# A change to a kernel

A Trainium2 kernel in raw Bass. Each change is traced through the code before it is run; then its result is given, and at the end why.

## The inputs

From the reference program:

~~~python
D_MODEL = 1024
BATCH = 1
SEQ = 256
DEPTH = 2
HEAD_DIM = 64
EPS = 1e-6
N_BRANCH = 3
CONV_WIDTH = D_MODEL
CONV_KERNEL = 31
RET_HEADS = 4
RET_QK_DIM = D_MODEL // RET_HEADS
RET_V_DIM = 2 * RET_QK_DIM
RET_CHUNK = 128
RET_THETA = 10000.0
ATTN_HEADS = D_MODEL // HEAD_DIM
ATTN_KV_HEADS = 4
ATTN_WINDOW = 128
ATTN_BLOCK = 128
ROPE_THETA = 500000.0
ROPE_DIM = HEAD_DIM // 4
IN_SPLITS = (
    2 * CONV_WIDTH,
    CONV_WIDTH,
    RET_HEADS * RET_QK_DIM,
    RET_HEADS * RET_QK_DIM,
    RET_HEADS * RET_V_DIM,
    RET_HEADS * RET_V_DIM,
    ATTN_HEADS * HEAD_DIM,
    ATTN_KV_HEADS * HEAD_DIM,
    ATTN_KV_HEADS * HEAD_DIM,
    ATTN_HEADS * HEAD_DIM,
    N_BRANCH * D_MODEL,
)
IN_WIDTH = sum(IN_SPLITS)
D_MIX = D_MODEL
N_Q_HEADS = 8
N_KV_HEADS = 2
GQA_GROUP = N_Q_HEADS // N_KV_HEADS
D_ATTN = N_Q_HEADS * HEAD_DIM
D_KV = N_KV_HEADS * HEAD_DIM
WINDOW = 128
ATT_BLOCK = 128
N_BUCKETS = 32
MAX_DISTANCE = 128
D_CONV = D_MIX // 4
CONV_WIDTH_2 = 3
def setup_inputs(seed=0):
    out = dict(first_inputs(seed))
    for name, value in second_inputs(seed + 1).items():
        if name != "x":
            out[name + "_2"] = value
    return out
def setup_inputs(seed=0):
    import zlib
    import numpy as np
    out = dict(_drawn_inputs(seed))
    spreads = {}
    factors = {'conv_b': 4.766,
     'conv_ln_g': 7.603,
     'conv_ln_b': 8.0,
     'q_norm_g': 8.0,
     'k_norm_g': 8.0,
     'attn_sink': 8.0,
     'norm1_g_2': 6.029,
     'norm2_g_2': 8.0,
     'q_norm_g_2': 8.0,
     'k_norm_g_2': 8.0,
     'attn_sink_2': 22.073,
     'sgu_b_2': 8.0,
     'out_norm_g_2': 6.944}
    for name, (base, spread) in spreads.items():
        noise = np.random.default_rng([zlib.crc32(name.encode()), seed]).standard_normal(out[name].shape)
        drawn = base * np.exp(spread * noise) if base else spread * noise
        out[name] = __import__('jax').numpy.asarray(drawn.astype(out[name].dtype))
    for name, factor in factors.items():
        out[name] = (out[name] * factor).astype(out[name].dtype)
    return out
~~~

## The kernel

This version passes the check below. Parts that the changes do not touch are left out, as marked.

~~~python
import numpy as np
from contextlib import ExitStack
import concourse.bass as bass
from concourse import mybir
F32 = mybir.dt.float32
F32R = mybir.dt.float32r
U32 = mybir.dt.uint32
ACT = mybir.ActivationFunctionType
ALU = mybir.AluOpType
AX = mybir.AxisListType
P = 128
DEPTH = 2
D = 1024
# ... lines 14 to 24 left out
class Plan:
    def __init__(self):
        self.steps, self.units, self.slots = [], 0, 0
    def add(self, name, kind, j=0, units=0, slots=0):
        self.steps.append(dict(name=name, kind=kind, j=j, u=self.units, nu=units, n=self.slots, ns=slots))
# ... lines 30 to 83 left out
            pl.add(name, "A", c, 2, 2)
        pl.add("attn_values", "T", pair, slots=1)
    pl.add("attn_act", "T")
    for c in range(2):
        half_units("w_attn_out", CH * c)
        pl.add("out2", "A", c, 2, 2)
    pl.add("decays", "T")
    def rgate(c):
        half_units("w_in", RG + CH * c)
        pl.add("rgate", "A", c, 2, 2)
    rgate(0)
    pl.add("ret_scores", "T", 0)
    rgate(1)
    pl.add("ret_values", "T", 0, slots=2)
    pl.add("ret_scores", "T", 1)
    rgate(2)
    pl.add("ret_out", "T", 0)
    pl.add("ret_values", "T", 1, slots=2)
    pl.add("ret_scores", "T", 2)
    rgate(3)
    pl.add("ret_out", "T", 1)
    pl.add("ret_values", "T", 2, slots=2)
    pl.add("ret_scores", "T", 3)
    for c in range(2):
        half_units("w_in", GL + 1024 + CH * c)
        pl.add("g1", "A", c, 2, 2)
    pl.add("ret_out", "T", 2)
    pl.add("ret_values", "T", 3, slots=2)
    pl.add("ret_out", "T", 3)
    for c in range(2):
        half_units("w_ret_out", CH * c, (0, 1024))
        pl.add("out1", "A", c, 4, 2)
    pl.add("merge_act", "T")
    for c in range(2):
        half_units("w_out", CH * c)
        pl.add("final", "A", c, 2, 2)
    assert len(src) == pl.units
    return pl, src
PLAN1, SRC1 = plan_first()
U1 = PLAN1.units
class Steps:
    def __init__(self, engine, sem):
        self.engine, self.sem, self.n = engine, sem, 0
    def step(self, ins):
        ins.then_inc(self.sem, 1)
        self.n += 1
        return self.n
    def wait(self, n=None):
        self.engine.wait_ge(self.sem, self.n if n is None else n)
    def link(self, ins):
        self.step(ins)
        self.wait()
def arena(nc, base):
    at = [base]
    def place(name, shape, dtype=F32, offset=None):
        size = 4
        for s in shape[1:]:
            size *= s
        if offset is None:
            offset = at[0]
            at[0] += (size + 31) // 32 * 32
        return nc.alloc_sbuf_tensor_at(name, shape, dtype, offset=offset)
    place.at = at
    return place
def fp32_pieces(w_hi, w_lo, x_hi, x_lo):
    return ((w_hi, x_hi), (w_hi, x_lo), (w_lo, x_hi))
CONSTS = dict(ident=128, cosr=256, sinr=256, mask=512, pos=512, neg=512, cosa=16, sina=16, iota=128, caus=128)
def const_offsets():
    at, out = 0, {}
    for k, n in CONSTS.items():
        out[k] = (at, n)
        at += n
    return out, at
COFF, CN = const_offsets()
P1 = dict(norm_g=8, dw=8 * TAPS, db=8, ln_g=8, ln_b=8, qg=64, kg=64, sink=16, decay=8)
def offsets(table):
    at, out = 0, {}
    for k, n in table.items():
        out[k] = (at, n)
        at += n
# ... lines 164 to 170 stand in the diff
def first_layer(nc, env, l, inp):
    x_dram = env["xd"]
    pb = arena(nc, env["base1"])
    Xr = pb("f_x", [P, NT, D])
    ada, c_row = Xr[:, 0, :], Xr[:, 1, :]
    n1 = COFF["iota"][0]
    CO = pb("f_const", [P, n1])
    PA = pb("f_par", [P, P1N])
    BG = pb("f_bgate", [P, D])
    con = {k: CO[:, a:a + n] for k, (a, n) in COFF.items() if a < n1}
    par = {k: PA[:, a:a + n] for k, (a, n) in P1OFF.items()}
    h_hi, h_lo = env["h_hi"], env["h_lo"]
    NRAW, NW = 2, 3
    raw = pb("f_raw", [P, NRAW, UNIT])
    w_hi = pb("f_whi", [P, NW, UNIT], F32R)
    w_lo = pb("f_wlo", [P, NW, UNIT], F32R)
    a_hi = pb("f_ahi", [P, KT, T], F32R)
    a_lo = pb("f_alo", [P, KT, T], F32R)
    ones = pb("f_ones", [P, P], offset=pb.at[0])
    merged = pb("f_merged", [P, NT, D])
    tg = pb("f_tg", [P, NT, D])
    tmp = pb("f_tmp", [P, 4, CH])
    stat = pb("f_stat", [P, 288 + HALF_MOD])
    minus_half = pb("f_mhalf", [P, 8])
    rt = pb("f_rt", [P, 2, P])
    conv_at = pb.at[0]
    VW = T + 2 * PADC
    vpad = pb("f_vpad", [P, KT, VW])
    cy = pb("f_cy", [P, KT, T])
    cg = pb("f_cg", [P, KT, T])
    rv = pb("f_rv", [P, NT, 2048], offset=conv_at)
    pt = pb("f_pt", [P, 2, CH], offset=conv_at + 16384)
    attn_at = pb.at[0]
    qT = pb("f_qT", [P, KT, T])
    kT = pb("f_kT", [P, 4, T])
    av = pb("f_av", [P, NT, T])
    ag = pb("f_ag", [P, NT, D])
    rg = pb("f_rg", [P, NT, 2048], offset=attn_at)
    rqT = pb("f_rqT", [P, KT, T])
    rkT = pb("f_rkT", [P, KT, T])
    assert pb.at[0] <= nc.sbuf_usable_end, (pb.at[0], nc.sbuf_usable_end)
    dec = pb("f_dec", [P, 2, CH], offset=conv_at + 16384)
    rog = pb("f_rog", [P, NT, CH], offset=conv_at + 20480)
    tmpx = tmp[:, :, :].rearrange("p (t a) n -> p t (a n)", t=NT)
    rtw = rt[:, :, :].rearrange("p a n -> p (a n)")
    tmpx8 = tmp[:, :, :].rearrange("p a (b n) -> p (a b) n", b=2)
    sm = tmp[:, :, :].rearrange("p (t a) n -> p t (a n)", t=2)
    qn = rqT[:, :, :].rearrange("p (t j b) n -> p t j (b n)", t=NT, j=2)
    kd = rkT[:, 0:4, :].rearrange("p (t b) n -> p t (b n)", t=NT)
    SS, RS, ASS, ARS, NMX, SUM, ES, RDEN, MV, RRS, BST, NSINK, MOD = (
        stat[:, a:b] for a, b in ((0, 2), (2, 4), (8, 56), (56, 104), (104, 136), (136, 168), (168, 200), (168, 200),
                                  (200, 216), (216, 224), (224, 272), (272, 288), (288, 288 + HALF_MOD)))
    with ExitStack() as cx:
        psA = cx.enter_context(nc.psum_tensor("f_psA", [P, 4, CH], F32))
        psS = cx.enter_context(nc.psum_tensor("f_psS", [P, 4, CH], F32))
        names = """in_x in_par in_bg raw0 raw1 hi_ready lo_ready unit_done acc_read small_ready small_read
            dve_step pool_step const_ready par_ready x_sq x_rstd x_norm h_hi_ready tanh_ready g_t
            a_sq a_ss a_rstd a_qn act_hi act_lo conv_y conv_sq conv_sd conv_u conv_t conv_p
            s_ready s_masked s_negmax s_exp s_sink pt_ready pt_read o_ready m_add
            decay_exp dec_arg dec_ready ro_ready r_var r_rstd r_og m_done x_done out_x in_crow in_ada ada_done out_mod""".split()
        S = {n: cx.enter_context(nc.semaphore("f_" + n)) for n in names}
        raw_in = [S["raw0"], S["raw1"]]
        steps = PLAN1.steps
        unit_step = {}
        for s in steps:
            for u in range(s["u"], s["u"] + s["nu"]):
                unit_step[u] = s
        by = {(s["name"], s["j"]): s for s in steps}
        small, m = {}, 0
        for name, count in (("norm", 4), ("tq0", 2), ("tq1", 2), ("tk", 2), ("conv", 2)):
            small[name] = m
            m += count
        m_attention = m
        small_after = {}
        for name, count in (("attn_act", 4), ("rs0", 1), ("rs1", 1), ("ro0", 2), ("rs2", 1), ("ro1", 2), ("rs3", 1), ("ro2", 2), ("ro3", 2),
                            ("merge_act", 4)):
            small_after[name] = m
            m += count
        small.update(small_after)
        def done(name, j=0):
            s = by[(name, j)]
            return s["u"] + s["nu"]
        def bias_of(branch):
            return inp["bgate"][bass.ds(l * 3 + branch, 1), :, :].rearrange("o p n -> p (o n)")
        with nc.Block() as block:
            @block.sync
            def _(sp):
                sp.dma_start(Xr[:, :, :], x_dram).then_inc(S["in_x"], 16)
                sp.dma_start(CO[:, :], inp["consts"][:, 0:n1]).then_inc(S["in_par"], 16)
                sp.dma_start(PA[:, :], inp["par1"][bass.ds(l, 1), :, :].rearrange("o p n -> p (o n)")).then_inc(S["in_par"], 16)
                def load(u, k):
                    src = inp["ws1"][bass.ds(l * U1 + u, 1), :, :].rearrange("o p n -> p (o n)")
                    sp.dma_start(raw[:, k, :], src).then_inc(raw_in[k], 16)
                sp.dma_start(BG[:, :], bias_of(0)).then_inc(S["in_bg"], 16)
                for k in range(NRAW):
                    load(k, k)
                for u in range(NRAW, U1):
# ... lines 268 to 274 stand in the diff
                        sp.dma_start(ada, inp["ada"][bass.ds(l * HALF_MOD + a, 1), :, :].rearrange("o p n -> p (o n)")).then_inc(S["in_ada"], 16)
                    sp.wait_ge(S["lo_ready"], u + 1 - NRAW)
                    load(u, u % NRAW)
                sp.wait_ge(S["ada_done"], HALF_MOD)
                sp.dma_start(inp["mod_cols"][bass.ds(l, 1), :, :].rearrange("o p n -> p (o n)"), MOD).then_inc(S["out_mod"], 16)
                sp.dma_start(Xr[:, :, :], x_dram).then_inc(S["in_x"], 16)
                sp.wait_ge(S["out_mod"], 16)
                sp.wait_ge(S["x_done"], 4)
                sp.dma_start(x_dram, Xr[:, :, :]).then_inc(S["out_x"], 16)
                sp.wait_ge(S["out_x"], 16)
            @block.tensor
            def _(pe):
                ident = con["ident"]
                pe.wait_ge(S["in_par"], 32)
                def small_bank(i):
                    if i >= 4:
                        pe.wait_ge(S["small_read"], i - 3)
                    return psS[:, i % 4, :]
                def transposes(first, src, waits=None):
                    for b in range(4):
                        bank = small_bank(first + b)
                        if waits:
                            waits(b)
                        for kk in range(2):
                            for t in range(NT):
                                c = 2 * b + kk
                                last = nc.tensor.transpose(bank[:, kk * T + t * P:kk * T + (t + 1) * P],
                                                           src[:, t, c * P:(c + 1) * P], ident)
                        last.then_inc(S["small_ready"], 1)
                pe.wait_ge(S["x_norm"], 2)
                transposes(small["norm"], tmpx)
                pe.wait_ge(S["small_read"], small["norm"] + 4)
                for s in steps:
                    name, kind, j, n = s["name"], s["kind"], s["j"], s["n"]
                    if s["ns"] and n + s["ns"] > 4 and kind != "T":
                        pe.wait_ge(S["acc_read"], n + s["ns"] - 4)
                    if kind == "B":
                        u = s["u"]
                        pe.wait_ge(S["lo_ready"], u + 1)
                        wh, wl = w_hi[:, u % NW, :], w_lo[:, u % NW, :]
                        for f in range(2):
                            for kt in range(KT):
                                c = kt * 256 + f * P
                                for i, (w, x) in enumerate(fp32_pieces(wh, wl, h_hi, h_lo)):
                                    last = nc.tensor.matmul(psA[:, n % 4, f * T:(f + 1) * T], w[:, c:c + P], x[:, kt, :],
                                                            start=kt == 0 and i == 0, stop=kt == KT - 1 and i == 2)
                        last.then_inc(S["unit_done"], 1)
                    elif kind == "A":
                        if name == "out0":
                            pe.wait_ge(S["act_lo"], 1)
                        elif name == "out2":
                            pe.wait_ge(S["small_read"], small["attn_act"] + 4)
                        elif name == "out1":
                            pe.wait_ge(S["small_read"], small["ro3"] + 2)
                        elif name == "final":
                            pe.wait_ge(S["small_read"], small["merge_act"] + 4)
                        own = name in ("out0", "out2", "final")
                        for v in range(s["nu"]):
                            u = s["u"] + v
                            pe.wait_ge(S["lo_ready"], u + 1)
                            wh, wl = w_hi[:, u % NW, :], w_lo[:, u % NW, :]
                            xh, xl = (a_hi, a_lo) if own or (name == "out1" and v < 2) else (h_hi, h_lo)
                            for t in range(NT):
                                for k in range(4):
                                    kt = (4 * v + k) % KT
                                    ts_ = slice(t * P, (t + 1) * P)
                                    for i, (x, w) in enumerate(fp32_pieces(xh, xl, wh, wl)):
                                        last = nc.tensor.matmul(psA[:, (n + t) % 4, :], x[:, kt, ts_],
                                                                w[:, k * CH:(k + 1) * CH],
                                                                start=v == 0 and k == 0 and i == 0,
                                                                stop=v == s["nu"] - 1 and k == 3 and i == 2)
                            last.then_inc(S["unit_done"], 1)
                    elif name == "tq":
                        for b in range(2):
                            bank = small_bank(small[f"tq{j}"] + b)
                            pe.wait_ge(S["a_qn"], NT * (j + 1))
                            for kk in range(2):
                                for t in range(NT):
                                    c = 2 * b + kk
                                    last = nc.tensor.transpose(bank[:, kk * T + t * P:kk * T + (t + 1) * P],
# ... lines 355 to 449 left out
            def _(act):
# ... lines 451 to 470 left out
                for t in range(NT):
                    nc.scalar.activation(tg[:, t, :], Xr[:, t, :], ACT.Square, accum_out=SS[:, t:t + 1]).then_inc(S["x_sq"], 1)
# ... lines 473 to 480 left out
                for s in steps:
                    name, j, n = s["name"], s["j"], s["n"]
                    if s["nu"]:
                        heads(s["u"] + s["nu"] + 1)
                        if name in ("glu_b", "cgate", "agate", "rgate", "aq", "akv"):
                            act.wait_ge(S["unit_done"], s["u"] + s["nu"])
# ... lines 487 to 510 left out
                        nc.scalar.activation(tmpx8, cy[:, :, :], ACT.Square).then_inc(S["conv_sq"], 1)
                    elif name == "conv_scale":
                        act.wait_ge(S["small_read"], small["conv"] + 2)
                        nc.scalar.activation(rtw, rtw, ACT.Sqrt).then_inc(S["conv_sd"], 1)
                        act.wait_ge(S["conv_u"], 1)
                        nc.scalar.activation(tmpx8, cy[:, :, :], ACT.Tanh, scale=0.5).then_inc(S["conv_t"], 1)
                        act.wait_ge(S["conv_p"], 1)
                        nc.scalar.activation(a_hi[:, :, :], cy[:, :, :], ACT.Copy, scale=0.25).then_inc(S["act_hi"], 1)
                    elif name in ("tq", "tk"):
                        m = small[f"tq{j}" if name == "tq" else "tk"]
                        dst = qT if name == "tq" else kT
                        for b in range(2):
                            act.wait_ge(S["small_read"], m + b)
                            act.wait_ge(S["small_ready"], m + b + 1)
                            k = (4 * j if name == "tq" else 0) + 2 * b
                            nc.scalar.activation(dst[:, k:k + 2, :].rearrange("p a n -> p (a n)"), psS[:, (m + b) % 4, :], ACT.Copy).then_inc(S["small_read"], 1)
                    elif name == "rv":
                        act.wait_ge(S["unit_done"], s["u"] + s["nu"])
                        act.wait_ge(S["act_lo"], 1)
                        for t in range(NT):
                            act.wait_ge(S["acc_read"], n + t)
                            nc.scalar.activation(rv[:, t, j * CH:(j + 1) * CH], psA[:, (n + t) % 4, :], ACT.Copy).then_inc(S["acc_read"], 1)
                    elif name == "attn_start":
                        def exps(p):
                            act.wait_ge(S["s_negmax"], p + 1)
                            for i in range(4):
                                row = sm[:, p % 2, i * T:(i + 1) * T]
                                c = 4 * p + i
                                ins = nc.scalar.activation(row, row, ACT.Exp, bias=NMX[:, c:c + 1], accum_out=SUM[:, c:c + 1])
                            ins.then_inc(S["s_exp"], 1)
                            for hh in range(2):
                                c = 4 * p + 2 * hh
                                ins = nc.scalar.activation(ES[:, c:c + 2], NMX[:, c:c + 2], ACT.Exp,
                                                           bias=par["sink"][:, 2 * p + hh:2 * p + hh + 1])
                            ins.then_inc(S["s_sink"], 1)
                        exps(0)
                    elif name == "attn_probs":
                        act.wait_ge(S["pt_ready"], j + 1)
                        if j:
                            act.wait_ge(S["o_ready"], j)
                        for hh in range(2):
                            nc.scalar.activation(pt[:, hh, :], psS[:, 2 + hh, :], ACT.Copy).then_inc(S["pt_read"], 1)
                        if j < 7:
                            exps(j + 1)
                    elif name == "attn_act":
                        cast_heads(small["attn_act"], a_hi, 4)
                    elif name == "merge_act":
                        cast_heads(small["merge_act"], a_hi, 4)
                    elif name == "decays":
                        def decay(h):
                            act.wait_ge(S["dec_arg"], h + 1)
                            nc.scalar.activation(dec[:, h % 2, :], dec[:, h % 2, :], ACT.Exp).then_inc(S["dec_ready"], 1)
                        decay(0)
                        decay(1)
                    elif name == "ret_values" and j < 2:
                        decay(j + 2)
                    elif name == "ret_out":
                        cast_heads(small[f"ro{j}"], (a_hi if j < 2 else h_hi)[:, 4 * (j % 2):4 * (j % 2) + 4, :], 2)
            @block.gpsimd
            def _(pool):
                own = Steps(pool, S["pool_step"])
                def rstd(dst, src, width, scale, done):
                    own.link(nc.gpsimd.tensor_scalar(dst, src, scale, EPS, ALU.mult, ALU.add))
                    nc.gpsimd.tensor_tensor(dst, dst, minus_half[:, 0:width], ALU.pow).then_inc(done, 1)
                own.step(nc.gpsimd.memset(minus_half[:, :], -0.5))
                nc.gpsimd.memset(ones[:, :], 1.0 / D).then_inc(S["const_ready"], 1)
                nc.gpsimd.memset(vpad[:, :, 0:PADC], 0.0).then_inc(S["const_ready"], 1)
                nc.gpsimd.memset(vpad[:, :, PADC + T:VW], 0.0).then_inc(S["const_ready"], 1)
                own.wait()
                pool.wait_ge(S["x_sq"], NT)
                rstd(RS, SS, NT, 1.0 / D, S["x_rstd"])
                for i in range(6):
                    pool.wait_ge(S["a_ss"], i + 1)
                    w = 8 if i < 4 else 4
                    rstd(ARS[:, 8 * i:8 * i + w], ASS[:, 8 * i:8 * i + w], w, 1.0 / 64, S["a_rstd"])
                for h in range(4):
                    pool.wait_ge(S["r_var"], h + 1)
                    rstd(RRS[:, 2 * h:2 * h + 2], MV[:, 4 * h:4 * h + 4].rearrange("p (t k) -> p t k", k=2)[:, :, 1], 2, 1.0, S["r_rstd"])
            @block.vector
            def _(dve):
# ... lines 591 to 596 stand in the diff
                        dve.wait_ge(S["hi_ready"], u + 1)
# ... lines 598 to 603 stand in the diff
                        casts[0] += 1
                        dve.wait_ge(S["act_hi"], casts[0])
                        V.scalar_tensor_tensor(dst_lo[:, 2 * b:2 * b + 2, :].rearrange("p a n -> p (a n)"), psS[:, (first + b) % 4, :], 0.5,
                                               dst_hi[:, 2 * b:2 * b + 2, :].rearrange("p a n -> p (a n)").bitcast(F32),
                                               ALU.mult, ALU.subtract).then_inc(S["small_read"], 1)
                dve.wait_ge(S["in_par"], 32)
                own.step(V.tensor_scalar(par["dw"], par["dw"], 0.5, None, ALU.mult))
                own.step(V.tensor_scalar(par["qg"], par["qg"], 0.125, None, ALU.mult))
                own.step(V.tensor_scalar(NSINK, par["sink"], -1.0, None, ALU.mult))
                dve.wait_ge(S["decay_exp"], 1)
                own.step(V.tensor_scalar(par["decay"], par["decay"], -1.0, None, ALU.mult))
                dve.wait_ge(S["x_rstd"], 1)
                dve.wait_ge(S["in_x"], 16)
                for t in range(NT):
                    V.tensor_scalar(tmpx[:, t, :], Xr[:, t, :], RS[:, t:t + 1], None, ALU.mult).then_inc(S["x_norm"], 1)
                rests(0)
                for kt in range(KT):
                    dve.wait_ge(S["h_hi_ready"], kt - kt % 2 + 2)
                    ins = V.scalar_tensor_tensor(h_lo[:, kt, :], psS[:, (small["norm"] + kt // 2) % 4, (kt % 2) * T:(kt % 2 + 1) * T],
                                                 par["norm_g"][:, kt:kt + 1], h_hi[:, kt, :].bitcast(F32), ALU.mult, ALU.subtract)
                    ins.then_inc(S["small_read"], 1) if kt % 2 else own.step(ins)
                taps_total = KT * TAPS
                tap_done = {}
                tap_next = [0]
                def taps(upto):
                    for i in range(tap_next[0], min(upto, taps_total)):
                        pair, r = divmod(i, 2 * TAPS)
                        k, f = divmod(r, 2)
                        ft = 2 * pair + f
                        w = par["dw"][:, ft * TAPS + k:ft * TAPS + k + 1]
                        v = vpad[:, ft, k:k + T]
                        if k == 0:
                            if f == 0:
                                dve.wait_ge(S["const_ready"], 3)
                                dve.wait_ge(S["acc_read"], by[("glu_a", pair)]["n"] + 1)
                            ins = V.tensor_scalar(cy[:, ft, :], v, w, par["db"][:, ft:ft + 1], ALU.mult, ALU.add)
                        else:
                            own.wait(tap_done[i - 2])
                            ins = V.scalar_tensor_tensor(cy[:, ft, :], v, w, cy[:, ft, :], ALU.mult, ALU.add)
                        if i == taps_total - 1:
                            ins.then_inc(S["conv_y"], 1)
                        else:
                            tap_done[i] = own.step(ins)
                    tap_next[0] = max(tap_next[0], min(upto, taps_total))
                u_tap0, u_tap1 = by[("glu_b", 1)]["u"], by[("conv_mean", 0)]["u"]
                bc8 = lambda ap: ap.rearrange("p (o n) -> p o n", o=1).to_broadcast([P, KT, T])
                def rotate_heads(x, t, heads_):
                    cos = con["cosa"][:, 8 * t:8 * t + 8].rearrange("p (a b n) -> p a b n", a=1, b=1).to_broadcast([P, heads_, 2, 8])
                    sin = con["sina"][:, 8 * t:8 * t + 8].rearrange("p (a b n) -> p a b n", a=1, b=1).to_broadcast([P, heads_, 2, 8])
                    xs = x[:, :, 0:16].rearrange("p h (b n) -> p h b n", b=2)
                    w = heads_ * 16
                    m1 = rt[:, 0, 0:w].rearrange("p (h b n) -> p h b n", h=heads_, b=2)
                    m2 = rt[:, 1, 0:w].rearrange("p (h b n) -> p h b n", h=heads_, b=2)
                    own.step(V.tensor_tensor(m1, xs, cos, ALU.mult))
# ... lines 658 to 677 stand in the diff
                        dve.wait_ge(S["tanh_ready"], tanh_at[n - 1] + 1)
                        for f in range(2):
                            V.scalar_tensor_tensor(vpad[:, 2 * j + f, PADC:PADC + T], tmp[:, tanh_at[n - 1] % 4, f * T:(f + 1) * T], 1.0,
                                                   A[0][:, f * T:(f + 1) * T], ALU.add, ALU.mult).then_inc(S["acc_read"], 1)
                    elif name == "cgate":
                        dve.wait_ge(S["tanh_ready"], tanh_at[n] + 1)
                        V.scalar_tensor_tensor(cg[:, 2 * j:2 * j + 2, :].rearrange("p a n -> p (a n)"), tmp[:, tanh_at[n] % 4, :], 1.0,
                                               A[0], ALU.add, ALU.mult).then_inc(S["acc_read"], 1)
                    elif name in ("agate", "rgate"):
                        dst = ag if name == "agate" else rg
                        for t in range(NT):
                            q = tanh_at[n + t]
                            dve.wait_ge(S["tanh_ready"], q + 1)
                            V.scalar_tensor_tensor(dst[:, t, j * CH:(j + 1) * CH], tmp[:, q % 4, :], 1.0, A[t],
                                                   ALU.add, ALU.mult).then_inc(S["acc_read"], 1)
                    elif name in ("aq", "akv"):
                        nh = 8 if name == "aq" else 4
                        for t in range(NT):
                            dve.wait_ge(S["a_sq"], asq + 1)
                            sq = tg[:, (asq % 4) // 2, (asq % 2) * CH:(asq % 2) * CH + nh * 64].rearrange("p (h n) -> p h n", n=64)
                            V.tensor_reduce(ASS[:, 8 * asq:8 * asq + nh], sq, AX.X, ALU.add).then_inc(S["a_ss"], 1)
                            asq += 1
                        for t in range(NT):
                            i = asq - NT + t
                            gain = (par["qg"] if nh == 8 else par["kg"]).rearrange("p (h n) -> p h n", h=1).to_broadcast([P, nh, 64])
                            if nh == 8:
                                x = qn[:, t, j, :].rearrange("p (h n) -> p h n", n=64)
                            else:
                                kx = kd[:, t, :].rearrange("p (h c n) -> p h c n", c=2, n=64)
                                x = kx[:, :, 0, :]
                                own.step(V.tensor_copy(av[:, t, :], A[t][:, 256:512]))
                            dve.wait_ge(S["a_rstd"], i + 1)
                            r = ARS[:, 8 * i:8 * i + nh].rearrange("p (h n) -> p h n", n=1).to_broadcast([P, nh, 64])
                            V.tensor_tensor(x, A[t][:, 0:nh * 64].rearrange("p (h n) -> p h n", n=64), r, ALU.mult).then_inc(S["acc_read"], 1)
                            dve.wait_ge(S["acc_read"], n + t + 1)
                            own.link(V.tensor_tensor(x, x, gain, ALU.mult))
                            ins = rotate_heads(x, t, nh)
                            if nh == 8:
                                ins.then_inc(S["a_qn"], 1)
                            else:
                                own.link(ins)
                                V.tensor_copy(kx[:, :, 1, :], x).then_inc(S["a_qn"], 1)
                    elif name in ("rq", "rk"):
                        dst = rqT if name == "rq" else rkT
                        cos = con["cosr"].rearrange("p (a n) -> p a n", a=1).to_broadcast([P, 2, T])
                        sin = con["sinr"].rearrange("p (a n) -> p a n", a=1).to_broadcast([P, 2, T])
                        x = A[0].rearrange("p (a n) -> p a n", a=2)
                        i = 0 if name == "rq" else 1
                        m1 = tg[:, i, 0:CH].rearrange("p (a n) -> p a n", a=2)
                        m2 = tg[:, i, CH:D].rearrange("p (a n) -> p a n", a=2)
                        own.step(V.tensor_tensor(m1, x, cos, ALU.mult))
                        V.tensor_tensor(m2, x, sin, ALU.mult).then_inc(S["acc_read"], 1)
                        dve.wait_ge(S["acc_read"], n + 1)
                        if (name, j) == ("rq", 0):
                            dve.wait_ge(S["small_ready"], small["tk"] + 2)
                        own.step(V.tensor_tensor(dst[:, 2 * j, :], m1[:, 0, :], m2[:, 1, :], ALU.subtract))
                        own.step(V.tensor_tensor(dst[:, 2 * j + 1, :], m1[:, 1, :], m2[:, 0, :], ALU.add))
                    elif name in ("g0", "g1", "g2"):
                        if j == 0:
                            bgs += 1
                            dve.wait_ge(S["in_bg"], 16 * bgs)
                            own.wait()
                        for t in range(NT):
                            V.tensor_tensor(tg[:, t, j * CH:(j + 1) * CH], A[t], BG[:, j * CH:(j + 1) * CH], ALU.add).then_inc(S["acc_read"], 1)
                    elif name in ("out0", "out1", "out2"):
                        for t in range(NT):
                            g = tg[:, t, j * CH:(j + 1) * CH]
                            m = merged[:, t, j * CH:(j + 1) * CH]
                            dve.wait_ge(S["g_t"], {"out0": 4, "out2": 8, "out1": 12}[name])
                            if name == "out0":
                                V.scalar_tensor_tensor(m, g, 1.0, A[t], ALU.add, ALU.mult).then_inc(S["acc_read"], 1)
                                continue
                            w = tmp[:, 2 + t, :]
                            V.scalar_tensor_tensor(w, g, 1.0, A[t], ALU.add, ALU.mult).then_inc(S["acc_read"], 1)
                            dve.wait_ge(S["acc_read"], n + t + 1)
                            V.tensor_tensor(m, m, w, ALU.add).then_inc(S["m_add" if name == "out2" else "m_done"], 1)
                    elif name == "conv_mean":
                        taps(taps_total)
                    elif name == "conv_centre":
                        dve.wait_ge(S["conv_y"], 1)
# ... lines 758 to 853 left out
                    if s["nu"] and u_tap0 <= s["u"] < u_tap1:
                        known = 2 * TAPS * (j + 1 if name == "glu_a" else j if name == "glu_b" else 4)
                        taps(min(known, taps_total * (s["u"] + s["nu"] - u_tap0) // (u_tap1 - u_tap0)))
# ... lines 857 to 896 left out
MODS = 48
def prepare(nc, env, inp):
# ... lines 899 to 906 left out
    with ExitStack() as cx:
        psb = cx.enter_context(nc.psum_tensor("p_psb", [P, H2, CH], F32))
        names = "in_c in_rel x_copied c_tanh_ready c_sum c_ready neg_row bias_mm bias_rows bias_out c_out".split()
        S = {n: cx.enter_context(nc.semaphore("p_" + n)) for n in names}
        with nc.Block() as block:
# ... lines 912 to 918 left out
            def _(act):
# ... lines 920 to 925 left out
                act.dma_start(inp["c_row"], c_act[:, :]).then_inc(S["c_out"], 16)
# ... lines 927 to 949 left out
def second_mixer(nc, env, l, inp):
# ... lines 951 to 997 left out
    with ExitStack() as cx:
# ... lines 999 to 1005 left out
        S = {n: cx.enter_context(nc.semaphore("s_" + n)) for n in names}
# ... lines 1007 to 1015 left out
        with nc.Block() as block:
# ... lines 1017 to 1161 left out
            def _(act):
# ... lines 1163 to 1177 left out
                for t in range(NT):
                    nc.scalar.activation(g1[:, :], Xr[:, t, :], ACT.Square, accum_out=SS[:, t:t + 1]).then_inc(S["x_sq"], 1)
# ... lines 1180 to 1184 left out
                for s in steps:
                    name, j, n = s["name"], s["j"], s["n"]
                    if s["nu"]:
                        heads(s["u"] + s["nu"] + 1)
                    if name in ("q", "kvsu"):
                        act.wait_ge(S["unit_done"], s["u"] + s["nu"])
# ... lines 1191 to 1194 left out
                    elif name == "mix":
# ... lines 1196 to 1201 left out
                        def exps(p):
                            act.wait_ge(S["s_negmax"], p + 1)
                            for t in range(NT):
                                for hh in range(2):
                                    row = sm[:, p % 2, hh * 384:hh * 384 + P] if t == 0 else sm[:, p % 2, hh * 384 + P:hh * 384 + 384]
                                    c = 4 * p + 2 * t + hh
                                    ins = nc.scalar.activation(row, row, ACT.Exp, bias=NMX[:, c:c + 1], accum_out=SUM[:, c:c + 1])
# ... lines 1209 to 1226 left out
                        for t in range(NT):
                            nc.scalar.activation(tmp[:, 2 + t, 0:256], ys[:, t, :], ACT.Square, accum_out=YSS[:, 2 + t:3 + t]).then_inc(S["y_sq"], 1)
                        act.wait_ge(S["acc_read"], n_heads + 4)
                        for t in range(NT):
                            nc.scalar.activation(tmp[:, t, :], ya[:, t, :], ACT.Square, accum_out=YSS[:, t:t + 1]).then_inc(S["y_sq"], 1)
# ... lines 1232 to 1237 left out
                    elif name == "norm2":
                        act.wait_ge(S["x_done"], 4)
                        for t in range(NT):
                            nc.scalar.activation(g1[:, :], Xr[:, t, :], ACT.Square, accum_out=SS2[:, t:t + 1]).then_inc(S["x_sq"], 1)
# ... lines 1242 to 1269 left out
            def _(dve):
# ... lines 1271 to 1314 left out
                for s in steps:
                    name, j, n = s["name"], s["j"], s["n"]
                    if s["nu"]:
                        rests(s["u"] + s["nu"] + 1)
                        dve.wait_ge(S["unit_done"], s["u"] + s["nu"])
# ... lines 1320 to 1472 left out
def peer(nc, env, l, inp):
# ... lines 1474 to 1495 left out
    c_row = pb("e_crow", [P, D], offset=B_at)
    ada = [pb("e_ada0", [P, D], offset=B_at + 4096), pb("e_ada1", [P, D], offset=hot_at + 6144)]
# ... lines 1498 to 1518 left out
    with ExitStack() as cx:
        ps = cx.enter_context(nc.psum_tensor("e_ps", [P, 8, CH], F32))
        names = """in_const in_keys raw0 raw1 raw2 in_x out_x hi_ready lo_pool lo_dve unit_done psd_read score_mm sc_copied
            dve_step t_sub t_exp iv_ready picks_mm picks_copied hot1_ready hot2_ready hot1_act dist_ready neg_ready w_mm w_read_dve w_read_act
            staged_mult weighted g_hi_ready g_lo_ready gate_mm gate_ready prod_done x_done in_crow in_ada ada_done out_mod""".split()
        S = {n: cx.enter_context(nc.semaphore("e_" + n)) for n in names}
# ... lines 1525 to 1534 left out
        with nc.Block() as block:
            @block.sync
            def _(sp):
# ... lines 1538 to 1551 left out
                for i in range(RING, NU):
                    if i == ADA_UNIT:
                        sp.wait_ge(S["staged_mult"], 1)
                        sp.dma_start(c_row[:, :], inp["c_row"]).then_inc(S["in_crow"], 16)
                    a = next_mod(i)
                    if a is not None:
                        if a >= 2:
                            sp.wait_ge(S["ada_done"], a - 1)
                        sp.dma_start(ada[a % 2][:, :], inp["ada"][MODS + a, :, :]).then_inc(S["in_ada"], 16)
# ... lines 1561 to 1564 left out
                sp.wait_ge(S["ada_done"], MODS)
# ... lines 1566 to 1578 left out
            def _(pe):
# ... lines 1580 to 1637 left out
                for g in range(GROUPS):
                    gates(g)
                    n = staged_after(g)
                    if n is not None:
# ... lines 1642 to 1653 left out
            def _(act):
# ... lines 1655 to 1717 left out
                for g in range(GROUPS):
# ... lines 1719 to 1722 left out
                    if n is not None:
# ... lines 1724 to 1744 left out
            def _(dve):
# ... lines 1746 to 1814 left out
                def modulation(i):
                    a = next_mod(i)
                    if a is not None:
                        if a == 0:
                            dve.wait_ge(S["in_crow"], 16)
                        dve.wait_ge(S["in_ada"], 16 * (a + 1))
                        V.scalar_tensor_tensor(ada[a % 2][:, :], ada[a % 2][:, :], 1.0, c_row[:, :], ALU.mult, ALU.mult,
                                               accum_out=modn[:, a:a + 1]).then_inc(S["ada_done"], 1)
# ... lines 1823 to 1846 left out
                for g in range(GROUPS):
# ... lines 1848 to 1851 left out
                    if n is not None:
# ... lines 1853 to 1855 left out
                for g in range(GROUPS - 4, GROUPS):
                    n = staged_after(g)
                    if n is not None:
# ... lines 1859 to 1864 left out
                for n in range(first, ND):
                    weigh(n)
                    rest(n + RING)
                    modulation(n - 2)
# ... lines 1869 to 1871 left out
                for x in range(NE):
# ... lines 1873 to 1875 left out
                    modulation(ND + x - 2)
# ... lines 1877 to 1941 left out
def second_arrays(c_2, rel_bias_2, w_ada_2, b_ada_2, norm1_g_2, norm2_g_2, w_in_2, q_norm_g_2, k_norm_g_2, attn_sink_2,
# ... lines 1943 to 1947 left out
    ada = np.empty((DEPTH * MODS, P, D), f)
    par = np.empty((DEPTH, P, P2N), f)
    for l in range(DEPTH):
        for u, (w, r0, c0, layout) in enumerate(SRC2):
            ws2[l * U2 + u] = unit_array(weights[w][l], r0, c0, layout)
        ada[l * MODS:(l + 1) * MODS] = w_ada_2[l].T.reshape(MODS, P, D)
# ... lines 1954 to 1967 left out
    return dict(c=np.tile(c_2[0], (P, 1)),
                rel=rel_bias_2, pick=pick, ada=ada, par2=par, ws2=ws2,
# ... lines 1970 to 1975 left out
def kernel(x, norm_g, w_in, b_gate, conv_dw, conv_b, conv_ln_g, conv_ln_b, ret_decay, q_norm_g, k_norm_g, attn_sink,
# ... lines 1977 to 1988 left out
    inp = {name: nc.dram_tensor(name, a.shape, mybir.dt.from_np(a.dtype), kind="ExternalInput").ap() for name, a in arrays.items()}
    inp["bias_rows"] = nc.dram_tensor("bias_rows", (P, H2, BIAS_N), F32, kind="Internal").ap()
    inp["c_row"] = nc.dram_tensor("c_row", (P, D), F32, kind="Internal").ap()
    inp["mod_cols"] = nc.dram_tensor("mod_cols", (2 * DEPTH, P, HALF_MOD), F32, kind="Internal").ap()
    inp["out"] = nc.dram_tensor("out", (P, NT, D), F32, kind="ExternalOutput").ap()
# ... lines 1994 to 1996 left out
~~~

## The check

Each version is built for the chip and then run in the instruction-level simulator with its race detector on. The run must end, and the outputs must be finite and agree with the reference within bounds. A version can fail by a data race, a semaphore race, a deadlock, NaN or inf, wrong values, a read of memory that it has not written, or a refusal by the build. The simulator fills memory that was never written with NaN and refuses most reads of bytes that still belong to an earlier tile. The race detector takes semaphore waits and drains, with what follows from them, as order. Queue order serves between TensorE's matmuls and transposes, except in the row-tile case below; on another engine it does not order a compute instruction's write after an earlier compute instruction's read, whatever the distance. It also counts as data races, when nothing orders them, two engines on one PSUM bank and 32-partition quadrant, reads included; two matmuls from different row tiles of one tiling mode into one bank and quadrant; and two Pool instructions in which different Q7 cores both read or both write the same 16 partitions, the cores being counted from each operand's start partition. A wait on an engine's compute instruction covers its earlier compute instructions. Most reads of SBUF or PSUM bytes last written under another tensor's name are refused, padding included.

## Change 1, to the kernel above

~~~diff
--- before.py
+++ after.py
@@ -164,7 +164,7 @@
     return out, at
 P1OFF, P1N = offsets(P1)
 HALF_MOD = 24
-ADA_FROM = 4
+ADA_FROM = 28
 def ada_tile(u):
     a, r = divmod(u - ADA_FROM, 2)
     return a if r == 0 and 0 <= a < HALF_MOD else None
@@ -268,7 +268,7 @@
                     if u == ADA_FROM:
                         sp.wait_ge(S["x_norm"], NT)
                         sp.dma_start(c_row, inp["c_row"]).then_inc(S["in_crow"], 16)
-                    a = ada_tile(u - 4)
+                    a = ada_tile(u)
                     if a is not None:
                         if a:
                             sp.wait_ge(S["ada_done"], a)
@@ -591,6 +591,13 @@
                 own = Steps(dve, S["dve_step"])
                 V = nc.vector
                 converted = [0]
+                def modulation(u):
+                    a = ada_tile(u)
+                    if a is not None:
+                        if a == 0:
+                            dve.wait_ge(S["in_crow"], 16)
+                        dve.wait_ge(S["in_ada"], 16 * (a + 1))
+                        V.scalar_tensor_tensor(ada, ada, 1.0, c_row, ALU.mult, ALU.mult, accum_out=MOD[:, a:a + 1]).then_inc(S["ada_done"], 1)
                 def rests(upto):
                     while converted[0] <= min(upto, U1 - 1):
                         u = converted[0]
@@ -598,6 +605,7 @@
                         V.tensor_tensor(w_lo[:, u % NW, :], raw[:, u % NRAW, :], w_hi[:, u % NW, :].bitcast(F32),
                                         ALU.subtract).then_inc(S["lo_ready"], 1)
                         converted[0] += 1
+                        modulation(u)
                 casts = [1]
                 def cast_rests(first, dst_hi, dst_lo, banks):
                     for b in range(banks):
@@ -658,20 +666,11 @@
                     own.link(V.tensor_tensor(m2, xs, sin, ALU.mult))
                     own.step(V.tensor_tensor(xs[:, :, 0, :], m1[:, :, 0, :], m2[:, :, 1, :], ALU.subtract))
                     return V.tensor_tensor(xs[:, :, 1, :], m1[:, :, 1, :], m2[:, :, 0, :], ALU.add)
-                def modulations(u):
-                    a = ada_tile(u)
-                    if a is not None:
-                        if a == 0:
-                            dve.wait_ge(S["in_crow"], 16)
-                        dve.wait_ge(S["in_ada"], 16 * (a + 1))
-                        V.scalar_tensor_tensor(ada, ada, 1.0, c_row, ALU.mult, ALU.mult, accum_out=MOD[:, a:a + 1]).then_inc(S["ada_done"], 1)
                 asq, aqn, gts, bgs = 0, 0, 0, 0
                 for s in steps:
                     name, j, n = s["name"], s["j"], s["n"]
                     if s["nu"]:
                         rests(s["u"] + s["nu"] + 1)
-                        for u in range(s["u"], s["u"] + s["nu"]):
-                            modulations(u)
                         dve.wait_ge(S["unit_done"], s["u"] + s["nu"])
                     A = [psA[:, (n + t) % 4, :] for t in range(NT)]
                     if name == "glu_a":
~~~

### Trace

1. The hunks, in order:
   - `ADA_FROM` goes from 4 to 28, so `ada_tile(u)` answers for other units.
   - The SP loop calls `ada_tile(u)` in place of `ada_tile(u - 4)`. It touches `ada` (Xr slot 0), `c_row` (Xr slot 1), `in_crow`, `in_ada` and `ada_done`.
   - `modulation(u)` is now defined before `rests`, with the old body.
   - `rests` calls `modulation(u)` after each `w_lo` subtract.
   - The old `modulations` and its per-step loop go.

2. Which units carry a tile? `a, r = divmod(u - 28, 2)` gives a=0 at u=28, a=1 at u=30, a=12 at u=52 and a=23 at u=74. For u=0, divmod(-28, 2) is (-14, 0), and `0 <= a` rejects it, so the early `rests(0)` makes no modulation.

3. Is there a unit 74 at all? If U1 were below 75, SP's `wait_ge(S["ada_done"], HALF_MOD)` could never be met. Part of the plan is left out, but the widths fix the total. IN_WIDTH is 2048+1024+1024+1024+2048+2048+1024+256+256+1024+3072 = 14848, and a unit holds 1024 rows by 256 columns or the same amount as half-units, so `w_in` takes 58. The steps `out0`, `out2`, `out1` and `final` take 4+4+8+4 = 20. U1 is 78, and the last tile at 74 fits with three units to spare.

4. First trip, u=28. SP enters having passed `lo_ready` >= 26 in iteration 27. It waits `x_norm` >= 2, which came long before, then loads `c_row` and tile 0 (a=0 needs no `ada_done`), then waits `lo_ready` >= 27 and loads unit 28. DVE subtracts unit 28 and then waits `in_crow` 16 and `in_ada` 16. Both DMAs were issued ahead of the raw load that the subtract itself needed.

5. Does a cycle form now that DVE blocks inside `rests`? At u=30 SP waits `ada_done` >= 1. That comes from `modulation(28)`, which needs tile 0, issued in iteration 28. At u=52 SP waits `ada_done` >= 12, given after the rest of unit 50, whose tile 11 and raw data were sent in iteration 50. At u=74 it waits 23, given after unit 72. SP would wait in the same iteration for `lo_ready` >= u-1, which means unit u-2 converted, so the new wait asks for an instruction directly behind that one. No wait points forward.

6. Can DVE reach unit u-2 without PE being starved? In a two-unit step at s, `rests(s + 3)` converts up to s+3. The modulations in it wait only for SP, and SP's iterations through s+3 need `lo_ready` up to s+2, or modulations up to s+1, which this same DVE loop supplies earlier. PE's `unit_done` is fed by `lo_ready`, incremented before each modulation. The cycle is not there.

7. Who else uses Xr slots 0 and 1? ACT's Square reads feed `x_sq`, then Pool's `x_rstd`, then DVE's `x_norm`. SP waits for the last of these before either overlay, so both early readers are covered. The slots are then held until about unit 74 instead of unit 50. The reload of `Xr` stands after SP's whole loop and after `ada_done` >= 24, so no modulation can meet x data.

8. Does the reload come too late for `final`? The lines of that step are left out. `out1` j=1 covers units 70 to 73 and calls `rests(75)`, so `modulation(74)` and `lo_ready` 76 are done before `final` begins. SP's last iteration, u=77, needs exactly 76, so the reload can be issued without anything from `final`.

9. Tile reuse: each modulation rewrites `ada` in place and increments `ada_done`. SP waits for that count before the next load, and DVE waits `16 * (a + 1)` before reading. Only one tile load is outstanding at a time, which satisfies the warning in the Trainium skill's DMA page about two DMAs sharing one semaphore.

10. Neighbours on DVE: the new placement sits between `w_lo` subtracts. It reads `ada` and `c_row` and writes `ada` and a `MOD` column, bytes 288 onward of `stat` per element index, apart from `raw`, `w_hi` and `w_lo`. The removed loop took only its own two waits with it, and they reappear in `modulation`. The DMA out of `MOD` still follows `ada_done` 24. Operands and shapes are those of the former call, all in SBUF.

11. Weighing: the riskiest access is the tile load into `ada` late in the stream, with DVE blocking for it inside `rests`. The line `sp.wait_ge(S["ada_done"], a)`, placed before the load, and issue of the tile before the raw unit close it. All 24 modulations fall within 78 units. The forecast is a pass, with a small remainder for left-out lines.

Verdict before the run: it passes the check (chance of passing: 94 in 100).

### Result

The version passed the check. It also gave the right result on a Trainium2 chip.

## Why change 1 passed

A near version deadlocked:

~~~text
DeadlockException: Deadlock detected!
simulate(): machine quiescent with 44 timeline(s) still parked — deadlock:
  core 0 I-19478: parked on SemWait { wait: SyncWait { sync_type: semaphore, id: 165, ant_name: Some("f_ada_done"), wait_mode: sem_ge_imm, wait_value: Some(20), wait_reg: None }, receive_overhead_ns: 0 }
  core 0 I-3686: parked on SemWait { wait: SyncWait { sync_type: semaphore, id: 117, ant_name: Some("f_lo_ready"), wait_mode: sem_ge_imm, wait_value: Some(71), wait_reg: None }, receive_overhead_ns: 29 }
~~~

From that version to this one:

~~~diff
--- before.py
+++ after.py
@@ -269,5 +269,5 @@
                         sp.wait_ge(S["x_norm"], NT)
                         sp.dma_start(c_row, inp["c_row"]).then_inc(S["in_crow"], 16)
-                    a = ada_tile(u - 2)
+                    a = ada_tile(u)
                     if a is not None:
                         if a:
@@ -592,4 +592,11 @@
                 V = nc.vector
                 converted = [0]
+                def modulation(u):
+                    a = ada_tile(u)
+                    if a is not None:
+                        if a == 0:
+                            dve.wait_ge(S["in_crow"], 16)
+                        dve.wait_ge(S["in_ada"], 16 * (a + 1))
+                        V.scalar_tensor_tensor(ada, ada, 1.0, c_row, ALU.mult, ALU.mult, accum_out=MOD[:, a:a + 1]).then_inc(S["ada_done"], 1)
                 def rests(upto):
                     while converted[0] <= min(upto, U1 - 1):
@@ -599,4 +606,5 @@
                                         ALU.subtract).then_inc(S["lo_ready"], 1)
                         converted[0] += 1
+                        modulation(u)
                 casts = [1]
                 def cast_rests(first, dst_hi, dst_lo, banks):
@@ -659,11 +667,4 @@
                     own.step(V.tensor_tensor(xs[:, :, 0, :], m1[:, :, 0, :], m2[:, :, 1, :], ALU.subtract))
                     return V.tensor_tensor(xs[:, :, 1, :], m1[:, :, 1, :], m2[:, :, 0, :], ALU.add)
-                def modulations(u):
-                    a = ada_tile(u)
-                    if a is not None:
-                        if a == 0:
-                            dve.wait_ge(S["in_crow"], 16)
-                        dve.wait_ge(S["in_ada"], 16 * (a + 1))
-                        V.scalar_tensor_tensor(ada, ada, 1.0, c_row, ALU.mult, ALU.mult, accum_out=MOD[:, a:a + 1]).then_inc(S["ada_done"], 1)
                 asq, aqn, gts, bgs = 0, 0, 0, 0
                 for s in steps:
@@ -671,6 +672,4 @@
                     if s["nu"]:
                         rests(s["u"] + s["nu"] + 1)
-                        for u in range(s["u"], s["u"] + s["nu"]):
-                            modulations(u)
                         dve.wait_ge(S["unit_done"], s["u"] + s["nu"])
                     A = [psA[:, (n + t) % 4, :] for t in range(NT)]
~~~

The weakest place is `sp.wait_ge(S["ada_done"], a)`, which SP meets before it loads raw unit `u`. It stays satisfiable because `modulation(u)` now runs in `rests`, directly after each `lo_ready` increment. At `u` = 28 + 2a, the awaited modulation belongs to unit `u` - 2. The same iteration's `lo_ready` wait already needs that unit converted, and the modulation's own tile was sent in iteration `u` - 2.

The near version used `ada_tile(u - 2)` and ran modulations only after `rests(s["u"] + s["nu"] + 1)`. SP's wait for `ada_done` 20 is at iteration 70. Tile 19 belongs to unit 66, the first of the four-unit `out1` step 66 to 69. DVE first runs `rests(71)`, which needs raw unit 70, still unsent. That closes the cycle. The message gives both `f_ada_done` 20 and `f_lo_ready` 71; the latter is likely PE waiting for unit 70. Two-unit steps escaped: `rests(s + 3)` ends before SP's wait at s + 4. The version before the change had `ada_tile(u - 4)`, whose wait fell at s + 6, beyond even `rests(s + 5)`.

The deciding rule, no wait upon work that its own later load feeds, comes from the code; the message confirms it.

The trace in hindsight. The forecast was right. Step 5 decided it: the new wait needs an instruction directly behind unit `u` - 2's conversion, so nothing points forward. One detail is false: step 10 puts the `MOD` column at bytes 288 onward of `stat`, but 288 is an element index of a float32 tile, so the bytes begin at 1152 of each partition's row; the operands stay apart all the same, and the forecast does not rest on it. Step 6 tested only "a two-unit step"; the four-unit `out1` steps, where the near version stopped, are covered by step 5's general argument. Step 3's total recounts to 58 + 20 = 78. It rests on widths because part of the plan is left out, and the near message's 20 and 71 fit it. Step 8 works without the left-out lines of `final`; its counts, `rests(75)` and `lo_ready` 76, hold. The simulator pass settles deadlock and race doubts there, and the separate chip run gave the right result.

To carry over. When a prefetch waits for a consumer on another engine, check the largest step's lookahead: the consumer must not sit behind conversions whose loads come after that wait in the prefetch queue.
